# A change to a kernel

A Trainium2 kernel in raw Bass. Each change is traced through the code before it is run; then its result is given, and at the end why.

## The inputs

From the reference program:

~~~python
D_MODEL = 1024
BATCH = 1
SEQ = 256
DEPTH = 2
HEAD_DIM = 64
CONV_CH = 512
CONV_K = 3
FOX_HEADS = 8
FOX_WIDTH = FOX_HEADS * HEAD_DIM
EVEN_IN = 3 * CONV_CH + 3 * FOX_WIDTH + FOX_HEADS
Q_BLOCK = 128
NSA_GROUPS = 4
NSA_HPG = 4
NSA_HEADS = NSA_GROUPS * NSA_HPG
NSA_WIDTH = NSA_HEADS * HEAD_DIM
NSA_KV = NSA_GROUPS * HEAD_DIM
CMP_LEN = 32
CMP_STRIDE = 16
SLC_LEN = 64
SLC_TOPN = 16
WINDOW = 512
SLC_QCHUNK = 16
ODD_IN = NSA_WIDTH + 6 * NSA_KV + 3 * NSA_HEADS
REL_BUCKETS = 32
REL_MAX_DIST = 128
PEER_HEADS = 8
PEER_NKEYS = 128
PEER_EXPERTS = PEER_NKEYS * PEER_NKEYS
PEER_QDIM = 128
PEER_TOPK = 16
PEER_CHUNK = 128
N_EVEN = (DEPTH + 1) // 2
N_ODD = DEPTH // 2
EPS = 1e-6
NEG_INF = -1e30
FORCE_SCORE = 1e6
N_HEADS = D_MODEL // HEAD_DIM
SWA_Q_HEADS = N_HEADS // 2
SWA_KV_HEADS = max(1, SWA_Q_HEADS // 4)
MOBA_HEADS = N_HEADS - SWA_Q_HEADS
SWA_WIDTH = SWA_Q_HEADS * HEAD_DIM
SWA_KV_WIDTH = SWA_KV_HEADS * HEAD_DIM
MOBA_WIDTH = MOBA_HEADS * HEAD_DIM
def setup_inputs(seed=0):
    out = dict(first_inputs(seed))
    for name, value in second_inputs(seed + 1).items():
        if name != "x":
            out[name + "_2"] = value
    return out
def setup_inputs(seed=0):
    import zlib
    import numpy as np
    out = dict(_drawn_inputs(seed))
    spreads = {}
    factors = {'ada_b': 3.166,
     'even_q_g': 8.0,
     'even_k_g': 8.0,
     'odd_b_gate': 48.79,
     'odd_q_g': 8.0,
     'odd_k_g': 8.0,
     'odd_cmp_pos': 4.393,
     'ada_b_2': 2.764,
     'mix_b_in_2': 5.7,
     'attn_sinks_2': 4.736,
     'group_gain_2': 8.207,
     'rel_table': 4.234}
    for name, (base, spread) in spreads.items():
        noise = np.random.default_rng([zlib.crc32(name.encode()), seed]).standard_normal(out[name].shape)
        drawn = base * np.exp(spread * noise) if base else spread * noise
        out[name] = jnp.asarray(drawn.astype(out[name].dtype))
    for name, factor in factors.items():
        out[name] = (out[name] * factor).astype(out[name].dtype)
    return out
~~~

## The kernel

This version passes the check below. Parts that the changes do not touch are left out, as marked.

~~~python
import math
from contextlib import ExitStack
import numpy as np
import concourse.bass as bass
from concourse import mybir
F32 = mybir.dt.float32
F32R = mybir.dt.float32r
U32 = mybir.dt.uint32
ALU = mybir.AluOpType
ACT = mybir.ActivationFunctionType
AX = mybir.AxisListType
P = 128
S = 256
TT = S // P
D = 1024
KD = D // P
# ... lines 17 to 24 left out
FF = 2816
NF = FF // P
NE = 128
# ... lines 28 to 46 left out
NVEC = 30
# ... lines 48 to 71 left out
FFN_UNITS = 3 * NF
HYB_UNITS = 2 + 16 + 8
HYB_SPLIT = 12 + 8
PHASES = ["mix0", "peer0", "mix1", "peer1", "ffn0", "hyb0", "ffn1", "ffn2", "hyb1", "ffn3"]
_SIZE = {"mix0": MIX0_UNITS, "mix1": MIX1_UNITS, "peer": PEER_UNITS, "ffn": FFN_UNITS, "hyb": HYB_UNITS}
def phase_units(name):
    return _SIZE[name] if name in _SIZE else _SIZE[name[:-1]]
def program(nc, xT, par, tab, vrow, cond, ada, stream, out):
# ... lines 80 to 82 left out
    for ph in phases:
# ... lines 84 to 90 left out
    for ph in PHASES:
        split0[ph] = nsplit
        nsplit += {"p": 2 * NE - NPLAIN, "f": 3 * NF, "h": HYB_SPLIT, "m": 0}[ph[0]]
    xhi0, xlo0 = {}, {}
    xhis = xlos = 0
    for ph in PHASES:
# ... lines 97 to 99 left out
    norm_no = {"mix0": 0, "peer0": 1, "mix1": 2, "peer1": 3}
    k = 4
    for ph in PHASES[4:]:
        norm_no[ph] = k
        k += 2
    with ExitStack() as ctx:
        place = {}
        def sb(name, shape, dt=F32):
            place[name] = -(-nc.sbuf_base // 32) * 32
            return ctx.enter_context(nc.sbuf_tensor(name, shape, dt))
        def over(name, other, shape, at=0, dt=F32R):
            return nc.alloc_sbuf_tensor_at(name, shape, dt, offset=place[other] + 4 * at)
        def sem(name):
# ... lines 113 to 118 stand in the diff
        hT = sb("hT", [P, KD, S])
        ring = sb("ring", [P, SLOTS, UNIT])
        mods = sb("mods", [P, NVEC, KD])
        prm = sb("prm", [P, NPAR])
# ... lines 123 to 129 stand in the diff
        pick = sb("pick", [P, 7, NE])
        flat = arena[:].rearrange("p a b -> p (a b)")
# ... lines 132 to 137 left out
        def pc(name, i=0, n=None):
            a, w = COL[name]
            return prm[:, a + i:a + i + (w - i if n is None else n)]
        ident, ones, bd, iota = pc("ident"), pc("ones"), pc("bd"), pc("iota")
        eps = small[:, 0:1]
        sq = cut(KD * S).rearrange("p (a b) -> p a b", a=KD)
# ... lines 144 to 160 left out
        assert og_at % 8 == 0 and late_at % 8 == 0 and late_at >= og_at + 2 * KD * S and late_at >= sum_at + 2 * NF * S
# ... lines 162 to 175 left out
        rows = cut(4).rearrange("p (a b) -> p a b", a=2)
# ... lines 177 to 200 left out
        ada_start = cut(FIRST * D).rearrange("p (a n) -> p a n", a=FIRST)
        assert used[0] <= ffn_at
        adaw = score[:].rearrange("p a g n -> p (a g n)").rearrange("p (a n) -> p a n", a=SLOTS)
        cond_late = hT[:].rearrange("p a b -> p (a b)")[:, 0:D]
        used[0] = end_at
        cond_ffn = cut(D)
        ada_ffn = cut(SLOTS * D).rearrange("p (a n) -> p a n", a=SLOTS)
        used[0] = sum_at
        hparts = over("hidden_parts", "arena", [P, 2, NF, S], sum_at)
        cut(2 * NF * S)
# ... lines 211 to 213 left out
        r_si = sb("r_si", [P, 16, TOPK], U32)
        r_sif = pick[:, 2:4, :].rearrange("p a b -> p (a b)").rearrange("p (g k) -> p g k", g=16)
        r_cv = pick[:, 4, :].rearrange("p (g k) -> p g k", g=PH)
        r_ci = sb("r_ci", [P, PH, TOPK], U32)
        r_ab = sb("r_ab", [P, 2, NE], U32)
        r_abf = pick[:, 5:7, :]
        r_out = sb("r_out", [P, TT, 3, NE])
        r_outT = sb("r_outT", [P, 3, S])
# ... lines 222 to 243 left out
        ysb = flat[:, NE * S - TT * D:].rearrange("p (t n) -> p t n", t=TT)
        pq = stat
        xt = x[:].rearrange("p a b -> p (a b)").rearrange("p (t d) -> p t d", t=TT)
# ... lines 247 to 253 stand in the diff
        o_root, o_inv = tok[:, 20:24], tok[:, 24:28]
        passed = sem("passed")
# ... lines 256 to 321 left out
        og_sum = sem("og_sum")
        og_std = sem("og_std")
# ... lines 324 to 332 stand in the diff
        x_squared = sem("x_squared")
        x_halved = sem("x_halved")
# ... lines 335 to 375 left out
            return PHASES.index(ph) >= 4
        def row_no(ph):
# ... lines 378 to 383 stand in the diff
            return ps[4 + kt // 2][:, kt % 2 * S:(kt % 2 + 1) * S]
        def next_hyb(ph):
            i = PHASES.index(ph) + 1
            return PHASES[i] if i < len(PHASES) and PHASES[i].startswith("hyb") else None
# ... lines 388 to 409 left out
        def wait_unit(pe, unit, it=0, per=0):
# ... lines 411 to 416 left out
        def parts_of(unit, n):
            if n in (split0["ffn0"] - 2, split0["ffn0"] - 1):
                return late[:, n % 2, :], low_of(unit)
            if n in (split0["ffn1"] + 2, split0["ffn2"] + 2, split0["ffn3"] + 2):
                return spare[:], low_of(unit)
            extra = late if n >= split0["ffn0"] else early
            four = n >= split0["ffn0"] or any(0 <= n - split0[ph] < DIRECT - NPLAIN for ph in ("peer0", "peer1"))
            return (extra if four and n % 4 >= 2 else whi)[:, n % 2, :], low_of(unit)
        def wait_used(eng, unit, it=0, per=0):
# ... lines 426 to 431 left out
        def _(sp):
            sp.dma_start(cond_early, cond[0:1, 0:D].to_broadcast([P, D])).then_inc(c_in, 16)
# ... lines 434 to 469 left out
        def _(pe):
# ... lines 471 to 490 left out
            def products_first(banks, unit, n, x_from, h_from):
# ... lines 492 to 505 left out
                for e, (out, (hi, lo)) in enumerate(zip(banks, parts)):
# ... lines 507 to 511 left out
            def products_t(bank, unit, n=P, it=0, per=0, brow=None):
                w = slot_of(unit)
                wait_unit(pe, unit, it, per)
                for tt in range(TT):
# ... lines 516 to 519 left out
                    if brow is not None:
                        mm = pe.matmul(out, ones[0:1, :], brow, start=False, stop=True)
                mm.then_inc(unit_done, 1)
            def busy(k, bank=ps[3]):
                for _ in range(k):
                    pe.matmul(bank[:, 0:P], ones, ones, start=True, stop=True)
            def sum_two(no, q):
                pe.wait_ge(sq_ready, 4 * no + q + 1)
                for kt in (2 * q, 2 * q + 1):
                    mm = pe.matmul(ps[0][:, 0:S], ones, sq[:, kt, :], start=(kt == 0), stop=(kt == KD - 1))
                if q == 3:
                    mm.then_inc(ss_ready, 1)
# ... lines 532 to 543 stand in the diff
                    for kt in range(KD):
                        mm = pe.matmul(hx(kt)[:, tt * P:(tt + 1) * P], xt[:, tt, kt * P:(kt + 1) * P], stat[:, tt, 0:P],
                                       start=True, stop=True)
# ... lines 547 to 550 left out
            def finish(unit, n, banks, lhs):
                parts = [parts_of(unit + e, n + e) for e in range(2)]
                for tt in range(TT):
                    toks = slice(tt * P, (tt + 1) * P)
                    for b in range(2):
                        cols = slice(b * 512, (b + 1) * 512)
                        for e, (hi, lo) in enumerate(parts):
# ... lines 558 to 567 left out
            def scores(g, k, inst):
# ... lines 569 to 575 left out
                else:
                    row = inst.get("row")
                    for tt in range(TT):
                        out = bank[:, 0:P] if tt == 0 else bank[:, P:TW]
                        n = P * (tt + 1)
                        mm = pe.matmul(out, inst["q"][h, tt * P:(tt + 1) * P], inst["k"][h, 0:n],
                                       start=True, stop=row is None)
                        if row is not None:
                            mm = pe.matmul(out, ones[0:1, :], row(n), start=False, stop=True)
# ... lines 585 to 618 left out
            def spread(unit, n, f):
                hi, lo = parts_of(unit, n)
                pe.wait_ge(wlo_ready, n + 1)
                for tt in range(TT):
                    toks = slice(tt * P, (tt + 1) * P)
                    for c, (part, w) in enumerate(((0, hi), (0, lo), (1, hi))):
                        for b in range(2):
                            mm = pe.matmul(ps[4 + 2 * tt + b][:, :], hparts[:, part, f, toks], w[:, b * 512:(b + 1) * 512],
                                           start=f == 0 and c == 0, stop=False)
                mm.then_inc(unit_done, 1)
# ... lines 629 to 643 left out
            def mix0(u):
# ... lines 645 to 675 left out
                insts = [dict(half=f, kind="full", q=qs_all[:, r], k=ks[:, r], begins=True, ends=True, last=f == 1,
                              v=[v_sb[:, 2 * r + b, f * HD:f * HD + HD] for b in range(2)],
                              row=lambda n, hd=2 * r + f: cumrow[0:1, hd, 0:n]) for r in range(4) for f in range(2)]
# ... lines 679 to 861 left out
            def hyb(ph, l, u):
# ... lines 863 to 917 left out
                for grp in range(2):
                    for tt in range(TT):
                        for kt in range(4):
                            mm = pe.matmul(ps[3][:, 2 * grp + tt:2 * grp + tt + 1], sq[:, 4 * grp + kt, tt * P:(tt + 1) * P],
                                           ones[:, 0:1], start=(kt == 0), stop=(kt == 3))
# ... lines 923 to 930 left out
            def ffn(ph, no, u):
                n = split0[ph]
                def column(c, it):
                    pe.wait_ge(ffn_h, it * 4 + (NF * no + c + 1))
# ... lines 935 to 937 left out
                pe.wait_ge(ffn_h, NF * no + 2)
                products_first([ps[w][:, 0:S] for w in range(3)], u, n, xlo0[ph], KD * norm_no_h[ph])
                products_split(ps[3][:, 0:S], u + 3, n + 3, xparts[:, 0], xparts[:, 1])
                with pe.Fori(0, NF // 4) as i:
# ... lines 942 to 959 stand in the diff
                keys = pc("keys", l * NE, NE)
                def query(hd):
# ... lines 962 to 1013 left out
                for k in range(DIRECT, DIRECT + BEFORE):
                    if k == DIRECT + 2:
                        for tt in range(TT):
                            pe.wait_ge(route_ready, TT * l + tt + 1)
                            for w, out in enumerate((ps[4][:, 0:S], route_j, route_g)):
                                mm = pe.transpose(out[:, tt * P:(tt + 1) * P], r_out[:, tt, w, :], ident)
# ... lines 1020 to 1034 left out
                ends = 8 if l else 4
                with pe.Fori(0, (NE - ends) // 4 - 1) as i:
                    for k in range(4, 8):
# ... lines 1038 to 1048 stand in the diff
                                                      x[:, kt, tt * P:(tt + 1) * P], ident)
                            mm.then_inc(x_turned, 1)
# ... lines 1051 to 1060 left out
                for b in range(2):
                    pe.wait_ge(y_act, b + 1)
                    pe.wait_ge(y_dve, b + 1)
                    for k in range(4 * b, 4 * b + 4):
                        for tt in range(TT):
                            c0 = (k % 2) * S + tt * P
                            mm = pe.transpose(ps[k // 2][:, c0:c0 + P], ysb[:, tt, k * P:(k + 1) * P], ident)
# ... lines 1068 to 1070 left out
            for ph in phases:
                if late_phase(ph):
                    turn_x(PHASES.index(ph) - 4, ps[0] if phases[phases.index(ph) - 1].startswith("hyb") else ps[3])
                elif ph != "peer1":
                    sum_squares(norm_no[ph])
                if ph != "mix0" and not late_phase(ph):
                    busy(13, ps[4])
                if ph == "mix0":
                    pe.wait_ge(tab_ready, 1)
                    for a, name in enumerate(("rel", "rel2")):
# ... lines 1081 to 1088 left out
                elif ph == "mix1":
                    mix1(u)
                elif ph.startswith("peer"):
                    peer(ph, int(ph[-1]), u)
                elif ph.startswith("ffn"):
                    ffn(ph, int(ph[-1]), u)
                else:
                    hyb(ph, int(ph[-1]), u)
        @block.scalar
        def _(act):
            def high(unit, n, it=0, per=0):
                hi, _ = parts_of(unit, n)
                wait_unit(act, unit, it, per)
                nc.scalar.copy(hi, raw_of(unit)).then_inc(whi_ready, 1)
            def have(func):
                act.drain()
                nc.scalar.activation(small[:, 30:31], eps, func)
            def norm_in(no, ph):
                i = phases.index(ph)
                have(ACT.Sqrt)
                for q in range(4):
                    if i:
                        act.wait_ge(x_ready, KD * (i - 1) + 2 * q + 2)
                    nc.scalar.activation(sq[:, 2 * q:2 * q + 2, :], x[:, 2 * q:2 * q + 2, :], ACT.Square).then_inc(sq_ready, 1)
                act.wait_ge(ss_ready, no + 1)
                nc.scalar.activation(stat[:, 0], ps[0][:, 0:S], ACT.Sqrt, bias=eps, scale=1.0 / D).then_inc(std_ready, 1)
                if ph.startswith("peer"):
                    have(ACT.Gelu_apprx_tanh)
            def shift(ph, vec):
                n = norm_no_h[ph]
                for kt in range(KD):
                    act.wait_ge(mid_ready, KD * n + kt + 1)
                    nc.scalar.activation(hT[:, kt, :], hT[:, kt, :], ACT.Identity, bias=mods[:, vec, kt:kt + 1]).then_inc(h_ready, 1)
            def turned_in(ph):
                no = PHASES.index(ph) - 4
                for kt in range(KD):
                    act.wait_ge(hx_ready, 4 * no + kt // 2 + 1)
                    out = xparts[:, 0, kt, :] if ph.startswith("ffn") else hT[:, kt, :]
                    nc.scalar.activation(out, hx(kt), ACT.Identity, bias=mods[:, vec_of(ph), kt:kt + 1],
# ... lines 1128 to 1138 stand in the diff
            def x_rooted_of(ph, tt):
                no = PHASES.index(ph) - 3
                act.drain()
                act.wait_ge(x_halved, TT * no + tt + 1)
                nc.scalar.activation(x_root[:, tt:tt + 1], x_sum[:, 2 * tt + 1:2 * tt + 2], ACT.Sqrt,
                                     bias=x_half[:, tt:tt + 1], scale=1.0 / D).then_inc(x_rooted, 1)
            def norm_out(ph, unit_last):
                no = PHASES.index(ph) - 4
                more = ph != phases[-1]
                def y_square(k):
                    if ph.startswith("hyb"):
                        act.wait_ge(y_mixed, 4 * int(ph[-1]) + k + 1)
                        y = piece_of(yt, k)
                    else:
                        if k < 3:
                            act.wait_ge(y_bank, 3 * row_no(ph) + k + 1)
# ... lines 1155 to 1158 left out
                def y_rooted_of(tt):
                    act.drain()
                    act.wait_ge(y_halved, TT * no + tt + 1)
                    nc.scalar.activation(y_root[:, tt:tt + 1], y_sum[:, 2 * tt + 1:2 * tt + 2], ACT.Sqrt,
                                         bias=y_half[:, tt:tt + 1], scale=1.0 / D).then_inc(y_rooted, 1)
# ... lines 1164 to 1182 left out
            def head_norm(c, bank, n=S, b=0, sums=ps[3]):
                nc.scalar.activation(hsq[:, 0:n], bank[:, 0:n], ACT.Square).then_inc(hn_sq, 1)
                act.wait_ge(hn_ss, c + 1)
                nc.scalar.activation(hstd[:, b, 0:n], sums[:, 0:n], ACT.Sqrt, bias=eps, scale=1.0 / HD).then_inc(hn_std, 1)
# ... lines 1187 to 1213 left out
            def mix0(u):
# ... lines 1215 to 1235 left out
                def conv(r):
# ... lines 1237 to 1239 left out
                    nc.scalar.copy(ccs, ps[(3 * r) % 2][:, 0:S]).then_inc(conv_c, 1)
# ... lines 1241 to 1251 left out
            def mix1(u):
# ... lines 1253 to 1282 left out
                def filled(j):
                    if j < 4:
                        wait_used(act, u + j)
                        nc.scalar.copy(kcv[:, j, :], ps[2 + j % 2][:, 0:S]).then_inc(kv_raw, 1)
# ... lines 1287 to 1303 left out
                    elif j == 16:
                        act.wait_ge(cmp_mm, 2)
                        nc.scalar.copy(vc_sb[0:NCMP, :, :], ps[3][0:NCMP, 0:2 * P].rearrange("p (a b) -> p a b", a=2)).then_inc(cmp_vc, 1)
                    elif j in (23, 27):
# ... lines 1308 to 1311 left out
                        nc.scalar.activation(sq[:, 2 * p:2 * p + 2, :], raw, ACT.Square).then_inc(hn_sq, 1)
# ... lines 1313 to 1327 left out
            def hyb(ph, l, u):
                n = split0[ph]
                act.drain()
                for q in range(4):
                    nc.scalar.copy(xparts[:, 0, 2 * q:2 * q + 2, :], hT[:, 2 * q:2 * q + 2, :]).then_inc(xhi_ready, 1)
# ... lines 1333 to 1335 left out
                nc.scalar.copy(v_sb[:, 2:4, :], ps[2][:, 0:S].rearrange("p (a b) -> p a b", a=2)).then_inc(v_ready, 1)
                wait_used(act, u + 2)
                nc.scalar.copy(v_sb[:, 0:2, :], ps[0][:, 0:S].rearrange("p (a b) -> p a b", a=2)).then_inc(v_ready, 1)
# ... lines 1339 to 1343 left out
                def gained(r):
# ... lines 1345 to 1347 left out
                    nc.scalar.activation(sq[:, chunk, :], oT[:, chunk, :], ACT.Square).then_inc(osq_ready, 1)
                for i in range(4):
# ... lines 1350 to 1362 left out
                    if i < 3:
                        wait_used(act, b + 3)
                        e = 4 * ((i + 1) % 2)
                        nc.scalar.copy(v_sb[:, e:e + 2, :], ps[0][:, 0:S].rearrange("p (a b) -> p a b", a=2)).then_inc(v_ready, 1)
# ... lines 1367 to 1376 left out
                have(ACT.Sqrt)
# ... lines 1378 to 1382 left out
                nc.scalar.activation(o_root, ps[3][:, 0:4], ACT.Sqrt, bias=eps, scale=1.0 / 512).then_inc(og_std, 1)
# ... lines 1384 to 1390 left out
            def ffn(ph, no, u):
# ... lines 1392 to 1395 left out
                def column(c, it=0, per=0, seen=0):
# ... lines 1397 to 1404 left out
                    act.wait_ge(ffn_h, seen + (NF * no + c + 3))
                    nc.scalar.copy(hparts[:, 0, seen + c, :], hid[:, c % 2, :]).then_inc(hhi_ready, 1)
                with act.Fori(0, NF // 4) as i:
                    for c in range(4):
                        column(c, i, 8, i * 4)
                for c in range(NF - 2, NF):
                    column(c)
                u, n = u + 2 * NF, n + 2 * NF
                with act.Fori(0, 2) as i:
                    for e in range(8):
                        wait_used(act, u + e, i, 8)
                        high(u + e + 3, n + e + 3, i, 8)
# ... lines 1417 to 1427 stand in the diff
                    if hd >= 2:
                        act.wait_ge(ps_ready, PH * l + hd - 1)
                    nc.scalar.copy(pq[:, hd % 2, :], ps[hd % 2][:, 0:S]).then_inc(pq_ready, 1)
                    act.wait_ge(ps_ready, PH * l + hd + 1)
                    for half in range(2):
                        c = nc.scalar.copy(score[:, :, 2 * hd + half, :],
# ... lines 1434 to 1438 left out
                for q in range(4):
                    nc.scalar.copy(xhi[:, 2 * q:2 * q + 2, :], hT[:, 2 * q:2 * q + 2, :]).then_inc(xhi_ready, 1)
# ... lines 1441 to 1458 left out
                for j in range(DIRECT):
                    gelu(j)
                    if j in EXP_AFTER:
# ... lines 1462 to 1464 left out
                        have(ACT.Gelu_apprx_tanh)
# ... lines 1466 to 1476 left out
                def activations_high(j, slot):
                    nc.scalar.copy(ahi[:, slot, :], arena[:, j, :]).then_inc(ahi_ready, 1)
# ... lines 1479 to 1502 left out
                        high(u + e + 2, n + e + 2, i, 4)
                for k in range(NE - ends, NE - 2):
# ... lines 1505 to 1512 stand in the diff
                            have(ACT.Sqrt)
                        e = k - NE + 6
                        c = nc.scalar.copy(piece_of(xt, e), ps[e][:, :])
# ... lines 1516 to 1531 left out
                for b in range(2):
                    nc.scalar.copy(ysb[:, 0, b * 512:(b + 1) * 512], ps[4 + b][:]).then_inc(y_act, 1)
# ... lines 1534 to 1537 left out
            for ph in phases:
                if late_phase(ph):
                    turned_in(ph)
                else:
                    norm_in(norm_no[ph], ph)
                    if ph == "mix0":
                        act.wait_ge(ada_read, 2)
                    shift(ph, vec_of(ph))
# ... lines 1546 to 1548 left out
                elif ph == "mix1":
                    mix1(u)
                elif ph.startswith("peer"):
                    peer(ph, int(ph[-1]), u)
                elif ph.startswith("ffn"):
                    ffn(ph, int(ph[-1]), u)
                else:
                    hyb(ph, int(ph[-1]), u)
# ... lines 1557 to 1560 left out
        def _(dve):
# ... lines 1562 to 1566 left out
            def norm_low(ph, xl, xh, freed=None):
                for q in range(4):
                    if freed is not None and q < 3:
                        dve.wait_ge(h_free, freed + q + 1)
                    elif freed is not None:
# ... lines 1572 to 1575 left out
            def norm_in(ph, vec, gain):
                V.scalar_tensor_tensor(out=acol[:], in0=mods[:, vec + 1, :], scalar=1.0, in1=gain, op0=ALU.add, op1=ALU.mult)
                if ph != "mix0":
                    dve.wait_ge(std_ready, norm_no[ph] + 1)
                    V.reciprocal(stat[:, 1], stat[:, 0])
                dve.drain()
                for kt in range(KD):
                    V.scalar_tensor_tensor(out=hT[:, kt, :], in0=x[:, kt, :], scalar=acol[:, kt:kt + 1], in1=stat[:, 1],
                                           op0=ALU.mult, op1=ALU.mult).then_inc(mid_ready, 1)
            def gain_of(ph):
# ... lines 1586 to 1600 stand in the diff
            def x_halved_of(ph, tt):
                no = PHASES.index(ph) - 3
                halved(x_half[:, tt:tt + 1], x_sum[:, 2 * tt:2 * tt + 1], x_squared, 4 * no + 2 * tt + 1, x_halved)
            def x_scaled_of(ph, tt):
# ... lines 1605 to 1608 left out
                V.tensor_scalar(stat[:, tt, 0:P], ident, x_inv[:, tt:tt + 1], None, ALU.mult).then_inc(x_scaled, 1)
            def turned_in(ph):
                vec = vec_of(ph)
                for q in range(4):
                    dve.wait_ge(h_ready, KD * norm_no_h[ph] + 2 * q + 2)
                    for kt in (2 * q, 2 * q + 1):
                        V.tensor_scalar(hT[:, kt, :], hx(kt), acol[:, kt:kt + 1], mods[:, vec, kt:kt + 1], ALU.mult, ALU.add)
# ... lines 1616 to 1618 left out
            def y_arrived(ph, k):
                if k < 3:
                    dve.wait_ge(y_bank, 3 * row_no(ph) + k + 1)
                else:
                    wait_used(dve, start[ph] + phase_units(ph) - 1)
            def add_gated(ph):
                nxt = next_ffn(ph)
# ... lines 1626 to 1632 stand in the diff
                    V.tensor_tensor(out=piece_of(yt, k), in0=ps[Y_BANK[k // 2][k % 2]][:, :],
                                    in1=row[:, k % 2 * 512:(k % 2 + 1) * 512], op=ALU.mult)
                    dve.drain()
# ... lines 1636 to 1647 left out
            def add_normed(ph):
                no = PHASES.index(ph) - 4
                hybrid = ph.startswith("hyb")
                more = ph != phases[-1]
                row = row_of(ph)
                nxt = next_ffn(ph)
# ... lines 1654 to 1660 stand in the diff
                    y_arrived(ph, k)
                    V.scalar_tensor_tensor(out=piece_of(yt, k), in0=ps[HYB_OUT[1][k // 2][k % 2]][:, :],
                                           scalar=o_inv[:, 2 + k // 2:3 + k // 2], in1=piece_of(yt, k),
                                           op0=ALU.mult, op1=ALU.add).then_inc(y_mixed, 1)
                def gate(k):
                    if hybrid:
# ... lines 1667 to 1670 left out
                    V.tensor_tensor(out=piece_of(gated, k), in0=y, in1=row[:, k % 2 * 512:(k % 2 + 1) * 512], op=ALU.mult)
# ... lines 1672 to 1677 left out
                def add(k):
                    V.scalar_tensor_tensor(out=piece_of(xt, k), in0=piece_of(gated, k), scalar=y_inv[:, k // 2:k // 2 + 1],
                                           in1=piece_of(xt, k), op0=ALU.mult, op1=ALU.add).then_inc(x_ready, 2)
                if hybrid:
# ... lines 1682 to 1723 left out
            def add_plain(ph, vec):
# ... lines 1725 to 1729 left out
                for n in range(KD):
                    if turned:
                        dve.wait_ge(y_turned, 4 * int(ph[-1]) + n // 2 + 1)
                    V.scalar_tensor_tensor(out=x[:, n, :], in0=y_of(n, 0 if turned else 4), scalar=mods[:, vec + 2, n:n + 1], in1=x[:, n, :],
                                           op0=ALU.mult, op1=ALU.add).then_inc(x_ready, 1)
                dve.drain()
            def head_norm(c, out, bank, gcol, n=S, b=0):
# ... lines 1737 to 1740 left out
                V.scalar_tensor_tensor(out=out, in0=bank[:, 0:n], scalar=gcol, in1=hrec[:, 0:n],
                                       op0=ALU.mult, op1=ALU.mult).then_inc(hn_out, 1)
# ... lines 1743 to 1792 left out
            def ada_take(v, c):
                dve.drain()
                V.tensor_tensor(out=mods[:, v, :], in0=vsum[:, c, :],
                                in1=pc("adab").rearrange("p (v k) -> p v k", v=NVEC)[:, v, :], op=ALU.add).then_inc(ada_read, 1)
# ... lines 1797 to 1801 left out
            def mix0(u):
# ... lines 1803 to 1811 left out
                V.scalar_tensor_tensor(out=ftmp[0:8, 1, :], in0=ftmp[0:8, 0, :], scalar=-1.0, in1=ftmp[0:8, 0, :],
                                       op0=ALU.mult, op1=ALU.min).then_inc(logf_ready, 1)
# ... lines 1814 to 1834 left out
                V.tensor_tensor_scan(cum[0:8, :], ftmp[0:8, 2, :], ftmp[0:8, 1, :], 0.0, ALU.mult, ALU.add).then_inc(cum_ready, 1)
# ... lines 1836 to 1838 left out
                def conv_mid(r):
                    dve.wait_ge(conv_c, r + 1)
                    wait_used(dve, u + 3 * r + 1)
                    V.tensor_tensor(out=u_pad[:, 2:S + 2], in0=ps[(3 * r + 1) % 2][:, 0:S], in1=ccs, op=ALU.mult).then_inc(conv_u, 1)
# ... lines 1843 to 1851 left out
                def conv_end(r):
                    dve.drain()
                    wait_used(dve, u + 3 * r + 2)
                    V.tensor_tensor(out=oT[:, r, :], in0=ps[(3 * r + 2) % 2][:, 0:S], in1=conv_t[:, 0, :],
                                    op=ALU.mult).then_inc(conv_out, 1)
# ... lines 1857 to 1873 left out
            def mix1(u, vec):
# ... lines 1875 to 1887 left out
                V.tensor_tensor(out=gsum, in0=ps[7][:, 0:TT * 48].rearrange("p (a b) -> p a b", a=TT),
                                in1=pc("bgate").unsqueeze(1).to_broadcast([P, TT, 48]), op=ALU.add).then_inc(gate_z, 1)
# ... lines 1890 to 1930 left out
                V.tensor_scalar(g3[:, 0, :, 0], g3[:, 0, :, 0], pc("rowmask"), None, ALU.mult).then_inc(gate_ready, 1)
# ... lines 1932 to 1953 left out
            def hyb(ph, l, u):
                bcol = prm[:, COL["mixb"][0] + 13 * l:COL["mixb"][0] + 13 * l + 13]
                def project(out, bank, col, scale):
                    V.tensor_scalar(out, bank[:, 0:S], col, scale, ALU.add, ALU.mult).then_inc(q_ready, 1)
# ... lines 1958 to 1974 left out
                def gained_low(r):
                    chunk = r // 2 + 4 * (r % 2)
                    dve.wait_ge(og_ready, KD * l + r + 1)
                    V.scalar_tensor_tensor(out=og[:, 1, chunk, :], in0=oT[:, chunk, :], scalar=prm[:, g0 + chunk:g0 + chunk + 1],
                                           in1=og[:, 0, chunk, :], op0=ALU.mult, op1=ALU.subtract).then_inc(og_low, 1)
# ... lines 1980 to 2020 left out
            def ffn(ph, no, u):
                n = split0[ph]
                m = ADA_FFN + 32 * no
                for f in range(NF):
# ... lines 2025 to 2032 left out
                    dve.wait_ge(silu_ready, NF * no + f + 1)
# ... lines 2034 to 2036 left out
                    V.tensor_tensor(out=hid[:, e, :], in0=ps[2 * e + 1][:, 0:S], in1=sl[:, e, :],
                                    op=ALU.mult).then_inc(ffn_h, 1)
                    low(g + 4, k + 4)
                    dve.wait_ge(hhi_ready, NF * no + f + 1)
                    V.tensor_tensor(out=hparts[:, 1, f, :], in0=hid[:, e, :], in1=hparts[:, 0, f, :],
                                    op=ALU.subtract).then_inc(hlo_ready, 1)
                u, n = u + 2 * NF, n + 2 * NF
                for f in range(NF - 2):
                    if f < NF - 3:
                        low(u + f + 3, n + f + 3)
# ... lines 2047 to 2056 stand in the diff
                u += PH
                n = split0[ph] - NPLAIN
                steps, lows = [0], [NPLAIN + POOL_LOWS]
# ... lines 2060 to 2073 left out
                def gates(tt):
# ... lines 2075 to 2080 left out
                    V.tensor_tensor(out=e3, in0=e3, in1=r_rec.unsqueeze(2).to_broadcast([P, PH, TOPK]),
                                    op=ALU.mult).then_inc(route_ready, 1)
# ... lines 2083 to 2171 left out
                def unit_times(j, it=0, per=0):
                    dve.wait_ge(gelu_ready, it * per + (NE * l + j + 3))
                    V.tensor_tensor(out=arena[:, it * per + j, :], in0=gel_of(j), in1=arena[:, it * per + j, :],
                                    op=ALU.mult).then_inc(unit_mult, 1)
                def weigh(g, it=0, per=0):
                    dve.wait_ge(g_ready, it * per + (S // 4 * l + g + 3))
                    a = arena[:].rearrange("p j (c b t) -> p j c b t", b=GB, t=4)[:, :, it + g // GB, g % GB, :]
                    V.tensor_tensor(out=a, in0=ps[4 + g % 2][:].rearrange("p (t j) -> p j t", t=4), in1=a,
                                    op=ALU.mult).then_inc(g_read, 1)
                def columns_hot(g, it=0, per=0):
                    dve.wait_ge(hot_ready, it * per + (S // 4 * l + g + 1))
                    V.tensor_tensor(out=hot_j[:, g % 2], in0=iota.unsqueeze(1).to_broadcast([P, 4, NE]),
                                    in1=route_j.rearrange("p (c b t) -> p c b t", b=GB, t=4)[:, it + g // GB, g % GB, :]
                                    .unsqueeze(2).to_broadcast([P, 4, NE]), op=ALU.is_equal).then_inc(column_ready, 1)
# ... lines 2186 to 2232 left out
                for e in range(NE):
# ... lines 2234 to 2236 left out
                    if e >= 8 and e % 5 in (0, 2):
                        if m == EARLY + 48 * l:
                            dve.wait_ge(c_ready, 2 + l)
# ... lines 2240 to 2246 stand in the diff
                    return
                wait_used(dve, u + NE - 1)
# ... lines 2249 to 2267 left out
            V.tensor_scalar(tabs[0:32, h0:h0 + 512], tabs[0:32, h0:h0 + 512], -1.0, None, ALU.mult).then_inc(tab_ready, 1)
# ... lines 2269 to 2275 left out
            for ph in phases:
                vec = vec_of(ph)
                if not late_phase(ph):
                    norm_in(ph, vec, pc("norm", KD * norm_no[ph], KD))
                elif ph.startswith("ffn"):
# ... lines 2281 to 2284 left out
                elif ph == "mix1":
                    mix1(u, vec)
                elif ph.startswith("peer"):
                    peer(ph, int(ph[-1]), u)
                elif ph.startswith("ffn"):
                    ffn(ph, int(ph[-1]), u)
                else:
                    hyb(ph, int(ph[-1]), u)
# ... lines 2293 to 2299 left out
        def _(pool):
# ... lines 2301 to 2316 left out
            def mix1():
# ... lines 2318 to 2331 left out
                def blocks(a):
                    pool.wait_ge(kv_raw, 2 * a + 2)
                    for c in range(2):
                        src = kcv[:, 2 * a + c, :]
                        toks = bass.AP(src.tensor, src.offset, [list(src.ap[0]), [1, CMP_LEN], [16, NCMP]])
                        G.tensor_tensor(out=blk[:, a, :, c, :], in0=toks,
                                        in1=pc("pos", a * CMP_LEN, CMP_LEN).unsqueeze(2).to_broadcast([P, CMP_LEN, NCMP]),
# ... lines 2339 to 2348 left out
            def hyb(ph, l):
# ... lines 2350 to 2352 left out
                for i in range(4):
                    for e in range(2):
# ... lines 2355 to 2360 stand in the diff
                for k in range(NPLAIN, NPLAIN + POOL_LOWS):
                    low(start[ph] + PH + k, split0[ph] + k - NPLAIN)
# ... lines 2363 to 2367 left out
                for g in range(S // 4):
                    pool.wait_ge(g_ready, S // 4 * l + g + 1)
                    pool.wait_ge(column_ready, S // 4 * l + g + 1)
                    for w in range(2):
                        m = G.tensor_tensor(out=hot[:, g % 2, w, :, :], in0=hot_j[:, g % 2],
                                            in1=parts[w][:, 4 * g:4 * g + 4].unsqueeze(2).to_broadcast([P, 4, NE]), op=ALU.mult)
# ... lines 2374 to 2379 left out
                pool.dma_start(cond_late, cond[0:1, l * D:(l + 1) * D].to_broadcast([P, D])).then_inc(c_late_in, 16)
                pool.dma_start(x[:], x_home).then_inc(x_back, 16)
                pool.wait_ge(g_read, S // 4 * (l + 1) + GB)
                m = EARLY + 48 * l
                for q in range(m, m + 48):
# ... lines 2385 to 2399 stand in the diff
                    pool.dma_start(bias_rows[16 * a:16 * a + 16], erow[0:16, a, :]).then_inc(bias_written, 16)
                pool.wait_ge(bias_written, 32)
            for ph in phases:
                if ph == "mix0":
                    mix0()
                elif ph == "mix1":
                    mix1()
                elif ph.startswith("peer"):
# ... lines 2408 to 2414 stand in the diff
norm_no_h = {ph: i for i, ph in enumerate(PHASES)}
def column_units(w):
# ... lines 2417 to 2437 left out
def weight_stream(a):
# ... lines 2439 to 2444 left out
    def experts(l):
        u = a["peer_u"][l].reshape(NE, NE, KD, P).transpose(1, 3, 2, 0).reshape(NE, P, UNIT)
        v = a["peer_v"][l].reshape(NE, NE, D).transpose(1, 0, 2)
# ... lines 2448 to 2548 left out
~~~

## The check

Each version is built for the chip and then run in the instruction-level simulator with its race detector on. The run must end, and the outputs must be finite and agree with the reference within bounds. A version can fail by a data race, a semaphore race, a deadlock, NaN or inf, wrong values, a read of memory that it has not written, or a refusal by the build. The simulator fills memory that was never written with NaN and refuses most reads of bytes that still belong to an earlier tile.

## Change 1, to the kernel above

~~~diff
--- before.py
+++ after.py
@@ -113,6 +113,7 @@
             return ctx.enter_context(nc.semaphore(name))
         bias_rows = nc.dram_tensor("bias_rows", (32, 512), F32).ap()
         bias_tiles = nc.dram_tensor("bias_tiles", (32, P, TW), F32).ap()
+        gate_home = nc.dram_tensor("gate_home", (7, D), F32).ap()
         x_home = nc.dram_tensor("x_home", (P, KD, S), F32).ap()
         ps = [ctx.enter_context(nc.psum_tensor(f"ps{i}", [P, 512], F32)) for i in range(8)]
         x = sb("x", [P, KD, S])
@@ -123,7 +124,7 @@
         stat = sb("stat", [P, 2, S])
         acol = sb("acol", [P, KD])
         small = sb("small", [P, 64])
-        tok = sb("tok", [P, 32])
+        tok = sb("tok", [P, 48])
         arena = sb("arena", [P, NE, S])
         score = sb("score", [P, TT, 16, NE])
         whi = sb("unit_high", [P, 2, UNIT], F32R)
@@ -247,7 +248,7 @@
         yt = gtmp[:].rearrange("p a b -> p (a b)").rearrange("p (t d) -> p t d", t=TT)
         hyb_yt = over("turned_outputs", "score", [P, TT, D], dt=F32)
         junk = sq.rearrange("p a b -> p (a b)").rearrange("p (q n) -> p q n", q=4)
-        spread_rows = sq.rearrange("p a b -> p (a b)").rearrange("p (r k n) -> p r k n", r=2, k=KD)
+        gate_cols = tok[:, 32:48].rearrange("p (r k) -> p r k", r=2)
         spare = over("unit_high_spare", "pick", [P, UNIT])
         y_sum, y_half, y_root, y_inv = tok[:, 0:4], tok[:, 4:6], tok[:, 6:8], tok[:, 8:10]
         x_sum, x_half, x_root, x_inv = tok[:, 10:14], tok[:, 14:16], tok[:, 16:18], tok[:, 18:20]
@@ -324,9 +325,10 @@
         og_inv = sem("og_inv")
         first_mixed = sem("first_mixed")
         y_mixed = sem("y_mixed")
-        row_spread = sem("row_spread")
-        row_summed = sem("row_summed")
+        gate_made = sem("gate_made")
+        row_home = sem("row_home")
         row_ready = sem("row_ready")
+        hyb_row_ready = sem("hyb_row_ready")
         y_squared = sem("y_squared")
         y_halved = sem("y_halved")
         y_rooted = sem("y_rooted")
@@ -378,6 +380,10 @@
             return PHASES.index(ph) - 3
         def row_of(ph):
             return arow[:, 1 if ph.startswith("hyb") else 0, :]
+        def row_arrived(ph):
+            if ph.startswith("hyb"):
+                return hyb_row_ready, 16 * (int(ph[-1]) + 1)
+            return row_ready, 16 * (1 if ph == "peer1" else int(ph[-1]) + 2)
         def piece_of(a, k):
             return a[:, k // 2, k % 2 * 512:(k % 2 + 1) * 512]
         def hx(kt):
@@ -532,12 +538,6 @@
             def sum_squares(no):
                 for q in range(4):
                     sum_two(no, q)
-            def sum_row(ph, bank):
-                pe.wait_ge(row_spread, row_no(ph) + 1)
-                for b in range(2):
-                    mm = pe.matmul(ps[bank + b][:, :], ones, spread_rows[:, bank // 2, 4 * b:4 * b + 4, :]
-                                   .rearrange("p k n -> p (k n)"), start=True, stop=True)
-                mm.then_inc(row_summed, 1)
             def turn_x(no, bank):
                 for tt in range(TT):
                     pe.wait_ge(x_scaled, TT * no + tt + 1)
@@ -942,18 +942,12 @@
                     for c in range(2, 6):
                         column(c, i)
                 u, n = u + 2 * NF, n + 2 * NF
-                for f in range(18):
+                for f in range(NF - 2):
                     pe.wait_ge(hlo_ready, NF * no + f + 1)
                     spread(u + f, n + f, f)
                 pe.wait_ge(hlo_ready, NF * (no + 1))
-                rows = [ph, next_hyb(ph)] if next_hyb(ph) else [ph]
-                for k, name in enumerate(rows):
-                    sum_row(name, 2 * k)
-                for f in range(18, NF - 2):
-                    spread(u + f, n + f, f)
                 pe.wait_ge(wlo_ready, n + NF)
                 finish(u + NF - 2, n + NF - 2, Y_BANK, lambda e, part, toks: hparts[:, part, NF - 2 + e, toks])
-                pe.wait_ge(row_ready, row_no(rows[-1]) + 1)
                 busy(12)
             def peer(ph, l, u):
                 h = lambda kt: hT[:, kt, :]
@@ -1038,11 +1032,8 @@
                         spread_t(u + k, n + k, a + k, i, 4, False, False)
                 if l:
                     for k in range(NE - 8, NE - 2):
-                        if k == NE - 8:
-                            sum_row(ph, 0)
                         if k == NE - 6:
                             pe.wait_ge(x_back, 16 * (l + 1))
-                            pe.wait_ge(row_ready, row_no(ph) + 1)
                             for kt in range(KD):
                                 for tt in range(TT):
                                     mm = pe.transpose(ps[2 * tt + kt // 4][:, kt % 4 * P:(kt % 4 + 1) * P],
@@ -1128,11 +1119,6 @@
                                          scale=acol[:, kt:kt + 1]).then_inc(h_ready, 1)
                 if ph.startswith("ffn"):
                     have(ACT.Silu)
-            def row_copy(ph, bank):
-                act.wait_ge(row_summed, row_no(ph) + 1)
-                row = row_of(ph)
-                nc.scalar.copy(row[:, 0:512], ps[bank][:, :])
-                nc.scalar.copy(row[:, 512:D], ps[bank + 1][:, :]).then_inc(row_ready, 1)
             def x_square(ph, k):
                 act.wait_ge(x_ready, KD * PHASES.index(ph) + 2 * (k + 1))
                 nc.scalar.activation(junk[:, k, :], piece_of(xt, k), ACT.Square, accum_out=x_sum[:, k:k + 1]).then_inc(x_squared, 1)
@@ -1417,11 +1403,7 @@
                 for f in range(16, NF - 3):
                     wait_used(act, u + f)
                     high(u + f + 3, n + f + 3)
-                    if f == 17:
-                        row_copy(ph, 0)
-                        if next_hyb(ph):
-                            row_copy(next_hyb(ph), 2)
-                        have(ACT.Sqrt)
+                have(ACT.Sqrt)
             def peer(ph, l, u):
                 for hd in range(PH):
                     wait_used(act, u + hd)
@@ -1505,8 +1487,6 @@
                     wait_used(act, u + k)
                     activations_high(k + 2, k % 2)
                     high(u + k + 2, n + k + 2)
-                    if l and k == NE - 8:
-                        row_copy(ph, 0)
                     if l and k >= NE - 6:
                         if k == NE - 6:
                             act.wait_ge(x_turned, 1)
@@ -1586,15 +1566,11 @@
                 vec = vec_of(ph)
                 V.scalar_tensor_tensor(out=acol[:], in0=mods[:, vec + 1, :], scalar=1.0,
                                        in1=pc("pre", KD * ((norm_no[ph] - 4) // 2), KD), op0=ALU.add, op1=ALU.mult)
-            def row_columns(col, r):
-                V.tensor_tensor(out=spread_rows[:, r], in0=ident.unsqueeze(1).to_broadcast([P, KD, P]),
-                                in1=col.unsqueeze(2).to_broadcast([P, KD, P]), op=ALU.mult).then_inc(row_spread, 1)
-            def gate_columns(ph, r):
-                V.scalar_tensor_tensor(out=acol[:], in0=mods[:, vec_of(ph) + 2, :], scalar=1.0 if ph.startswith("hyb") else 0.5,
-                                       in1=pc("post", KD * ((norm_no[ph] - 4) // 2), KD), op0=ALU.mult, op1=ALU.mult)
-                dve.drain()
-                row_columns(acol[:], r)
-                dve.drain()
+            def gate_columns(ph):
+                hybrid = ph.startswith("hyb")
+                V.scalar_tensor_tensor(out=gate_cols[:, int(hybrid)], in0=mods[:, vec_of(ph) + 2, :], scalar=1.0 if hybrid else 0.5,
+                                       in1=pc("post", KD * ((norm_no[ph] - 4) // 2), KD), op0=ALU.mult,
+                                       op1=ALU.mult).then_inc(gate_made, 1)
             def halved(out, sums, semaphore, count, signal):
                 dve.wait_ge(semaphore, count)
                 V.tensor_scalar(out, sums, 1.0 / D, EPS, ALU.mult, ALU.add).then_inc(signal, 1)
@@ -1626,7 +1602,7 @@
                 for k in range(2):
                     low(start[nxt] + k, split0[nxt] + k)
                 row = row_of(ph)
-                dve.wait_ge(row_ready, row_no(ph) + 1)
+                dve.wait_ge(*row_arrived(ph))
                 dve.wait_ge(xt_ready, 1)
                 def gated(k):
                     y_arrived(ph, k)
@@ -1654,7 +1630,7 @@
                 gated = hyb_yt if hybrid else yt
                 for k in range(2 if nxt else 0):
                     low(start[nxt] + k, split0[nxt] + k)
-                dve.wait_ge(row_ready, row_no(ph) + 1)
+                dve.wait_ge(*row_arrived(ph))
                 def mix(k):
                     if k == 0:
                         dve.wait_ge(first_mixed, int(ph[-1]) + 1)
@@ -2047,10 +2023,10 @@
                     if no < 3 and f % 5 in (1, 3, 4):
                         ada_next(m, cond_ffn)
                         m += 1
-                    if f == 5:
-                        gate_columns(ph, 0)
-                    if f == 10 and next_hyb(ph):
-                        gate_columns(next_hyb(ph), 1)
+                    if f == 0:
+                        gate_columns(ph)
+                        if next_hyb(ph):
+                            gate_columns(next_hyb(ph))
                     if f == 12 and ph != phases[-1]:
                         gain_of(phases[phases.index(ph) + 1])
             def peer(ph, l, u):
@@ -2240,7 +2216,6 @@
                         ada_next(m, cond_late)
                         m += 1
                     if l and e == NE - 20:
-                        row_columns(mods[:, vec_of(ph) + 2, :], 0)
                         gain_of(next_ffn(ph))
                 assert m == EARLY + 48 * (l + 1)
                 if l:
@@ -2355,6 +2330,11 @@
                         pool.wait_ge(o_read, i * 2 + (e + pair0[ph] - 1))
                         for f in range(2):
                             bias(e, f, i + (16 + 4 * f) if e == 0 else i * 2 + (24 + f))
+            def row_out(ph, col):
+                row = gate_home[row_no(ph):row_no(ph) + 1, :]
+                pool.dma_start(row.rearrange("a (k p) -> p (a k)", p=P), col, allow_slow_non_contiguous=True).then_inc(row_home, 16)
+            def row_in(ph):
+                pool.dma_start(row_of(ph), gate_home[row_no(ph):row_no(ph) + 1, :].to_broadcast([P, D])).then_inc(row_arrived(ph)[0], 16)
             def peer(ph, l):
                 pool.wait_ge(x_ready, KD * phases.index(ph))
                 pool.dma_start(x_home, x[:]).then_inc(x_saved, 16)
@@ -2385,15 +2365,35 @@
                     if q >= m + SLOTS:
                         pool.wait_ge(ada_used, q - SLOTS + 1)
                     pool.dma_start(adaw[:, q % SLOTS], ada[q]).then_inc(ada_late[q % SLOTS], 16)
+                if l:
+                    row_out(ph, mods[:, vec_of(ph) + 2, :])
+                    pool.wait_ge(row_home, 16)
+                    row_in(ph)
             def ffn(ph, no):
                 if no == 0:
                     pool.wait_ge(x_ready, KD * phases.index(ph))
                     pool.dma_start(cond_ffn, cond[0:1, D:2 * D].to_broadcast([P, D])).then_inc(c_late_in, 16)
                 m = ADA_FFN + 32 * no
-                for q in range(m, m + 32):
+                rows = [ph, next_hyb(ph)] if next_hyb(ph) else [ph]
+                for q in range(m, m + (32 if no < 3 else 0)):
                     if q >= ADA_FFN + SLOTS:
                         pool.wait_ge(ada_used, q - SLOTS + 1)
                     pool.dma_start(ada_ffn[:, q % SLOTS], ada[q]).then_inc(ada_late[q % SLOTS], 16)
+                    if q == m + 25:
+                        rows_out(rows)
+                    if q == m + 28:
+                        rows_in(rows)
+                if no == 3:
+                    rows_out(rows)
+                    rows_in(rows)
+            def rows_in(rows):
+                pool.wait_ge(row_home, 16 * (row_no(rows[-1]) + 1))
+                for name in rows:
+                    row_in(name)
+            def rows_out(rows):
+                for name in rows:
+                    pool.wait_ge(gate_made, row_no(name))
+                    row_out(name, gate_cols[:, int(name.startswith("hyb"))])
             def bias_out():
                 pool.wait_ge(tab_ready, 2)
                 for a in range(2):
@@ -2408,7 +2408,7 @@
                     peer(ph, int(ph[-1]))
                 elif ph.startswith("hyb"):
                     hyb(ph, int(ph[-1]))
-                elif ph != "ffn3":
+                else:
                     ffn(ph, int(ph[-1]))
 def vec_of(ph):
     return 3 * PHASES.index(ph)
~~~

### Trace

1. The hunks, in order.
- New DRAM tensor `gate_home` (7, D).
- `tok` grows from 32 to 48 words per partition.
- `spread_rows` (an alias of `sq`) goes; `gate_cols = tok[:, 32:48]` comes as [P, 2, 8].
- Semaphores `row_spread` and `row_summed` go; `gate_made`, `row_home` and `hyb_row_ready` come. `row_arrived` gives a semaphore and a count.
- PE: `sum_row` goes, with its uses in `ffn` and `peer` (ps[0] to ps[3]) and two waits on `row_ready`.
- ACT: `row_copy` goes; `have(ACT.Sqrt)` moves behind the loop.
- DVE: `gate_columns` writes `gate_cols` at f == 0 and no longer writes `acol`; `row_columns` goes; the row waits use `row_arrived`.
- Pool: `row_out` and `row_in` DMAs in peer1 and in all four ffn phases; ffn3 now runs on Pool.

2. Row numbers. `row_no` is index minus 3: peer1 0, ffn0 1, hyb0 2, ffn1 3, ffn2 4, hyb1 5, ffn3 6. Seven rows fit `gate_home`.

3. `gate_made`. DVE adds one per `gate_columns`: ffn0 1, hyb0 2, ffn1 3, ffn2 4, hyb1 5, ffn3 6. Pool waits `gate_made >= row_no(name)`, the same numbers. peer1 makes no column and does not wait for one. The counts agree.

4. `row_home`. peer1 gives 16, and Pool waits for 16. ffn0 and hyb0 bring it to 48 against 16*(2+1) = 48. ffn1: 64 against 64. ffn2 and hyb1: 96 against 96. ffn3: 112 against 112. Can the two DMAs in flight together meet a wait early? Each wait asks for the full sum of everything issued, so no partial mixture satisfies it. The Trainium skill's DMA page warns about a wait for less than that, which does not occur here.

5. `row_ready` and `hyb_row_ready`. `row_ready`: peer1 16, ffn0 32, ffn1 48, ffn2 64, ffn3 80, and `row_arrived` gives 16*(int+2) = 32, 48, 64, 80. `hyb_row_ready`: 16 and 32. Can ffn0's increments land before peer1's 16? ffn0's `row_in` needs `gate_made >= 1`, made by DVE in `ffn`, after `add_gated` did `dve.wait_ge(*row_arrived(ph))`. The same chain runs through `add_normed` for the others. Hyb0's wait in `add_normed` precedes ffn2's columns. Separate semaphores keep the two rows of one ffn phase apart.

6. Reuse of `arow` and `gate_cols`. ffn0's `row_in` overwrites `arow[:, 0]`, read by `add_gated`. DVE's `gated` is followed by `dve.drain()`, and the `gate_made` increment comes from much later in DVE's stream. ffn1 rewrites `gate_cols[:, 0]` after DVE has waited for ffn0's `row_ready`, whose DMA was issued only behind `row_home >= 48`, so the earlier read of the columns is done. The hyb half is reused only in ffn2, past hyb0's wait.

7. Are the mods columns ready at the new time? `mods` has 30*8 = 240 chunks. The two peers take 48 each and three ffn phases 32 each, leaving EARLY = 48. ffn0 needs vectors 14 and 17; peer1 completes chunks 96 to 143, vectors 12 to 17. ffn1 needs 20, from ffn0's chunks 144 to 175 (18 to 21). ffn2 needs 23, from ffn1's 176 to 207. hyb1 needs 24+2 = 26, chunks 208 to 215, which are made within ffn2 itself. That column was read at f == 10 and is now read at f == 0. The second loop calls `ada_next` for f%5 in (1, 3, 4) over 20 trips, which is 12 calls, so 20 of the 32 fall in the first loop, whose lines are left out. Twenty chunks cover 26 and 27, so 26 is formed before f == 0 if `ada_take` follows its eighth chunk. Where it is called is left out. The drain at the head of the next `ada_take` also separates 26's write from this read. ffn3 needs 29, complete after ffn2.

8. Does Pool hang at q == m + 25? `score` holds 4096 words per partition and is cut into SLOTS pieces of D, so SLOTS = 4. At q = m+25 Pool has passed `ada_used >= m+22`. DVE has used 20 at f == 0, the 21st at f == 1, the 22nd at f == 3, so `gate_columns` at f == 0 is already behind. No circle: DVE's next chunks m+22 to m+25 are issued before `rows_out`. At q = m+28 `rows_in` waits only for Pool's own DMAs. For ffn3 the chunk range is empty; Pool waits for `gate_made` 6, and DVE reaches f == 0 without a row, because `add_normed` comes later. In peer1 the row work follows all 48 chunks.

9. peer1's source. `mods[:, 9+2]` is vector 11, chunks 88 to 95, made in peer0. Pool passed `x_ready >= KD * 3` at the head of `peer`, increments DVE made in mix1. Written and ordered.

10. DMA shapes. `row.rearrange("a (k p) -> p (a k)", p=P)` gives [128, 8], steps 1 and 128; the unit dim a has step 1024 = 8*128, so it merges. The source is [128, 8] float32 in SBUF with partitions in dim 0. Element k*128+p gets column k of partition p, the same order as the old identity-and-ones sum. The last dim has step 128, so 1024 four-byte runs, 64 per engine: slow, but the skill's page on DMA only calls it one descriptor per element. `row_in` broadcasts a [1, D] source with step 0, as `cond` loads do; a source may repeat. Its DRAM read follows the full `row_home` count.

11. The removed waits on PE. In peer1, transposes into ps[0] to ps[3] at k == NE-6 lose the wait for `row_ready`. It protected ACT's read of ps[0] and ps[1] in `row_copy`, which is gone. Are older readers of those banks open? Each arena product passes gelu and `weigh`, and from j == DIRECT on `unit_times` too, before `activations_high`, so those bank reads are upstream of the ahi values PE needs; `x_back` also lies behind `g_read` on Pool. In `ffn`, `busy(12)` writes ps[3]; its readers are finished by `hlo_ready` NF*(no+1), still waited for. `spread` uses ps[4] to ps[7]. ACT no longer reads ps[0] to ps[3] for rows.

12. `acol` and drains. Only `gain_of` at f == 12 and the peer1 call write `acol` now, at old places, so turned-in readers gain time. The drains of `gate_columns` served its own chain `acol` then `row_columns`; the new form is a single instruction and Pool waits on its semaphore.

13. Where is `arow`? Its definition is left out. peer1's row now lands after `ada_used` m+44, that is after DVE's e == 117 (22 pairs from e = 10 and 12), where ACT's copy sat at k = 120. In ffn it lands after the 25th chunk (f == 8), not at f == 17. An alias still live in that gap would race, but none is visible. `gate_cols` uses tok words 32 to 47; named pieces end at 28, and the old tensor ended at 32.

14. Space and base. The growth is 64 bytes per partition; `place` rounds to 32 bytes, so aliases stay aligned.

15. The forecast: counts, reuse and order all close on printed lines. The riskiest access is hyb1's column read of `mods` vector 26 at f == 0, supported by the 20 chunks consumed before it. The place of `arow` and the unseen `ada_take` call remain the open points. A pass is the likely result.

Verdict before the run: it passes the check (chance of passing: 82 in 100).

### Result

The version passed the check. It also gave the right result on a Trainium2 chip.

## Why change 1 passed

A near version failed with a semaphore race:

~~~text
SemaphoreRace: Pool (I-18986) waits for semaphore $200 row_home >= 32, which can be met by Pool (I-18976) (incremented it to 32) and also by Pool (I-18978) (incremented it to 48): on hardware the wait may pass after either.
~~~

From that version to this one:

~~~diff
--- before.py
+++ after.py
@@ -329,4 +329,5 @@
         row_home = sem("row_home")
         row_ready = sem("row_ready")
+        hyb_row_ready = sem("hyb_row_ready")
         y_squared = sem("y_squared")
         y_halved = sem("y_halved")
@@ -380,4 +381,8 @@
         def row_of(ph):
             return arow[:, 1 if ph.startswith("hyb") else 0, :]
+        def row_arrived(ph):
+            if ph.startswith("hyb"):
+                return hyb_row_ready, 16 * (int(ph[-1]) + 1)
+            return row_ready, 16 * (1 if ph == "peer1" else int(ph[-1]) + 2)
         def piece_of(a, k):
             return a[:, k // 2, k % 2 * 512:(k % 2 + 1) * 512]
@@ -1598,5 +1603,5 @@
                     low(start[nxt] + k, split0[nxt] + k)
                 row = row_of(ph)
-                dve.wait_ge(row_ready, 16 * (row_no(ph) + 1))
+                dve.wait_ge(*row_arrived(ph))
                 dve.wait_ge(xt_ready, 1)
                 def gated(k):
@@ -1626,5 +1631,5 @@
                 for k in range(2 if nxt else 0):
                     low(start[nxt] + k, split0[nxt] + k)
-                dve.wait_ge(row_ready, 16 * (row_no(ph) + 1))
+                dve.wait_ge(*row_arrived(ph))
                 def mix(k):
                     if k == 0:
@@ -2330,6 +2335,5 @@
                 pool.dma_start(row.rearrange("a (k p) -> p (a k)", p=P), col, allow_slow_non_contiguous=True).then_inc(row_home, 16)
             def row_in(ph):
-                pool.wait_ge(row_home, 16 * (row_no(ph) + 1))
-                pool.dma_start(row_of(ph), gate_home[row_no(ph):row_no(ph) + 1, :].to_broadcast([P, D])).then_inc(row_ready, 16)
+                pool.dma_start(row_of(ph), gate_home[row_no(ph):row_no(ph) + 1, :].to_broadcast([P, D])).then_inc(row_arrived(ph)[0], 16)
             def peer(ph, l):
                 pool.wait_ge(x_ready, KD * phases.index(ph))
@@ -2364,4 +2368,5 @@
                 if l:
                     row_out(ph, mods[:, vec_of(ph) + 2, :])
+                    pool.wait_ge(row_home, 16)
                     row_in(ph)
             def ffn(ph, no):
@@ -2378,9 +2383,12 @@
                         rows_out(rows)
                     if q == m + 28:
-                        for name in rows:
-                            row_in(name)
+                        rows_in(rows)
                 if no == 3:
                     rows_out(rows)
-                    row_in(ph)
+                    rows_in(rows)
+            def rows_in(rows):
+                pool.wait_ge(row_home, 16 * (row_no(rows[-1]) + 1))
+                for name in rows:
+                    row_in(name)
             def rows_out(rows):
                 for name in rows:
~~~

The likeliest break was two transfers in flight on one counter. ffn0 sends its own columns and hyb0's to `gate_home`, each adding 16 to `row_home`, which peer1 left at 16. `rows_in` waits once, for `16 * (row_no(rows[-1]) + 1)` = 48, the full sum, before either row is read back.

In the near version `row_in` waited per row. ffn0's wait for 32 stood behind both sends, so hyb0's increment could meet it too. The message names this shape: `row_home >= 32`, met by the increment to 32 and also by the one to 48. That the two are ffn0's and hyb0's sends follows from the counts. The deciding rule is in the message; the Trainium skill's DMA page gives the mechanism: engines finish independently, so two DMAs sharing a semaphore can fill each other's count.

The return path had the same form: both read-backs raised `row_ready`, and DVE waited for `16 * (row_no(ph) + 1)`. The separate `hyb_row_ready` and the counts of `row_arrived` remove it; no message shows that half failing (not run separately).

The next ffn phase cannot add early: its `gate_made` increments follow DVE's wait on the previous ffn row. The chip run also gave the right result.

The trace in hindsight. The forecast was right. Steps 4 and 5 decided it: every `row_home` wait asks for everything issued so far (16, 48, 64, 96, 112), and the hyb rows have their own semaphore (16, 32). Step 12 is false in "Only `gain_of` at f == 12 and the peer1 call write `acol` now": the printed `norm_in` also writes `acol[:]` in the early phases. The slip does not touch the late phases' ordering argument. Step 11's "`x_back` also lies behind `g_read` on Pool" is not borne out by the print: the printed `pool.wait_ge(g_read, ...)` stands after the DMA that raises `x_back`, and the lines before it are left out. Step 13's "In ffn it lands after the 25th chunk (f == 8)" is false for ffn3, which has no chunks: its row can be read back as soon as `gate_made` reaches 6 at f == 0 and the columns are home. Steps 7, 11 and 13 leaned on left-out lines: where `ada_take` is called, the arena readers, and where `arow` lies. The pass settles for the simulator that vector 26 is ready at f == 0 and that no live alias of `arow` is hit.

To carry over. When a change sends two DMAs on one semaphore before waiting, check that each wait asks for the sum of all increments issued by then, or that any increment it leaves out is ordered after the wait or after the increments it counts, or that each transfer has its own semaphore, on the way out and on the way back.
